# A change to a kernel

A Trainium2 kernel in raw Bass. Each change is traced through the code before it is run; then its result is given, and at the end why.

## The inputs

From the reference program:

~~~python
D_MODEL = 1024
BATCH = 1
SEQ = 256
DEPTH = 1
N_META = 16
EPS = 1e-6
BLOCK = 128
D_RNN = D_MODEL
RG_BLOCKS = 8
RG_BS = D_RNN // RG_BLOCKS
CONV_W = 4
RG_C = 8.0
MLA_HEADS = 16
Q_LORA = 384
KV_LORA = 256
QK_NOPE = 64
QK_ROPE = 32
V_DIM = 64
ROPE_BASE = 10000.0
PEER_HEADS = 8
PEER_NKEYS = 128
PEER_EXPERTS = PEER_NKEYS * PEER_NKEYS
PEER_QDIM = 256
PEER_TOPK = 16
IN_SIZES = (D_RNN, D_RNN, Q_LORA, KV_LORA, QK_ROPE, D_MODEL, D_MODEL)
IN_SPLITS = tuple(int(s) for s in np.cumsum(IN_SIZES)[:-1])
D_IN = int(sum(IN_SIZES))
DEPTH_2 = 2
N_A_LAYERS = DEPTH_2 // 2
N_B_LAYERS = DEPTH_2 - N_A_LAYERS
D_FF = ((8 * D_MODEL // 3) + 127) // 128 * 128
CONV_WIDTH = 31
HEAD_DIM = 128
N_HEADS = D_MODEL // HEAD_DIM
MOBA_BLOCK = 256
MOBA_TOPK = 3
Q_CHUNK = 32
RMS_EPS = 1e-6
LN_EPS = 1e-5
MACARON_WEIGHT = 0.5
NEG_INF = -1e30
_drawn_inputs = setup_inputs
def setup_inputs(seed=0):
    out = dict(first_inputs(seed))
    for name, value in second_inputs(seed + 1).items():
        if name != "x":
            out[name + "_2"] = value
    return out
def setup_inputs(seed=0):
    import zlib
    import numpy as np
    out = dict(_drawn_inputs(seed))
    spreads = {}
    factors = {'norm1_g': 3.36,
     'rg_ba': 8.0,
     'rg_bx': 6.246,
     'q_norm_g': 6.457,
     'kv_norm_g': 6.664,
     'final_g': 4.05,
     'ffn_norm_post_2': 3.606,
     'mix_norm_pre_2': 3.025,
     'mix_norm_post_2': 2.845,
     'conv_ln_b_2': 2.671,
     'kv_norm_2': 4.657,
     'norm2_g': 5.156,
     'conv_b_in_2': 4.89,
     'conv_b_dw_2': 3.556}
    for name, (base, spread) in spreads.items():
        noise = np.random.default_rng([zlib.crc32(name.encode()), seed]).standard_normal(out[name].shape)
        drawn = base * np.exp(spread * noise) if base else spread * noise
        out[name] = __import__('jax').numpy.asarray(drawn.astype(out[name].dtype))
    for name, factor in factors.items():
        out[name] = (out[name] * factor).astype(out[name].dtype)
    return out
~~~

## The kernel

This version passes the check below. Parts that the changes do not touch are left out, as marked.

~~~python
from contextlib import ExitStack
import numpy as np
import concourse.bass as bass
from concourse import mybir
ACT = mybir.ActivationFunctionType
ALU = mybir.AluOpType
AX = mybir.AxisListType
BF16 = mybir.dt.bfloat16
F32 = mybir.dt.float32
F32R = mybir.dt.float32r
I32 = mybir.dt.int32
U32 = mybir.dt.uint32
D = 1024
NC = D // 128
NMETA = 16
NX = 256
T = NMETA + NX
NFF = 22
HEADS1 = 16
NOPE, ROPE, VD = 64, 32, 64
HEADS2 = 8
PH, PK, NKEY = 8, 16, 128
CW, DWW = 4, 31
SLAB = 8
NRAW, NSPLIT = 3, 4
NPE = 4
# ... lines 27 to 32 stand in the diff
LAG = 1
BIG = 1e30
PARAMS = (
    [("g1", NC), ("cw", CW * NC), ("cb", NC), ("ba", NC), ("bx", NC), ("lam", NC), ("gq", 3), ("gkv", 2),
     ("g2", NC), ("gf", NC)]
    + [(f"fpre{i}", NC) for i in range(4)] + [(f"fpost{i}", NC) for i in range(4)]
    + [(f"mpre{i}", NC) for i in range(2)] + [(f"mpost{i}", NC) for i in range(2)]
    + [("bin", 2 * NC), ("bdw", NC), ("lng", NC), ("lnb", NC), ("bout", NC), ("kvn", NC), ("wdw", DWW * NC)]
)
PCOL = {}
_n = 0
for _name, _w in PARAMS:
    PCOL[_name] = _n
    _n += _w
NPAR = _n
def n_tiles():
    block1 = 8 * (2 + 1 + 3 + 8 + 8 + 8 + 8) + 16 + 3 * 16 + 2 * 8 + 2 * 8 + 3 * 64
# ... lines 50 to 53 left out
class Queue:
    def __init__(self, engine, sem):
        self.e, self.sem, self.n, self.seen = engine, sem, 0, {}
    def __call__(self, ins):
        ins.then_inc(self.sem, 1)
# ... lines 59 to 62 left out
    def wait(self, *tokens):
        for sem, value in tokens:
            if value > self.seen.get(id(sem), 0):
                self.seen[id(sem)] = value
                self.e.wait_ge(sem, value)
class Program:
    def __init__(self, nc, stream):
# ... lines 70 to 73 left out
        self.V = Queue(nc.vector, sem("s_dve"))
        self.A = Queue(nc.scalar, sem("s_act"))
        self.P = Queue(nc.tensor, sem("s_pe"))
        self.G = Queue(nc.gpsimd, sem("s_pool"))
        self.S = Queue(nc.sync, sem("s_sp"))
        self.order = []
        self.PS = self.ctx.enter_context(nc.psum_tensor("PS", [128, 8, 512], F32))
        self.free = [[] for _ in range(8)]
        self.cnt = 0
    def sb(self, name, shape, dt=F32, ctx=None, side="left"):
        return (ctx or self.ctx).enter_context(self.nc.sbuf_tensor(name, shape, dt, side=side))
    def load(self, dst, src, queue=None):
        sem = self.sem(f"s_ld{self.cnt}")
        self.cnt += 1
        (queue or self.S).e.dma_start(dst, src).then_inc(sem, 16)
        return (sem, 16)
    def mark(self):
        return [q.last() for q in (self.V, self.A, self.P, self.G)]
    def fence(self, ends=None):
        for q in (self.V, self.A, self.G):
            q.wait(*(ends or self.mark()))
    def bank(self, b):
        assert self.free[b] is not None, b
        self.P.wait(*self.free[b])
        self.free[b] = None
        return self.PS[:, b, :]
    def ring_init(self):
        nc = self.nc
        self.raw = [self.sb(f"raw{i}", [128, SLAB * 128]) for i in range(NRAW)]
        self.whi = [self.sb(f"whi{i}", [128, SLAB * 128], F32R) for i in range(NSPLIT)]
        self.wlo = [self.sb(f"wlo{i}", [128, SLAB * 128], F32R) for i in range(NSPLIT)]
        self.s_raw = [self.sem(f"s_raw{i}") for i in range(NRAW)]
        self.hi_tok, self.lo_tok, self.used = {}, {}, {}
        self.pos, self.ready, self.lo_next, self.share = 0, 0, 0, 0
    def fetch(self, s):
        if s >= NSLAB:
            return
        if s >= NRAW:
            self.S.wait(self.lo_tok[s - NRAW])
        self.S.e.dma_start(self.raw[s % NRAW][:, :], self.stream[s]).then_inc(self.s_raw[s % NRAW], 16)
    def landed(self, s):
        return (self.s_raw[s % NRAW], 16 * (s // NRAW + 1))
    def split_hi(self, s):
        self.A.wait(self.landed(s), *([self.used[s - NSPLIT]] if s >= NSPLIT else []))
        self.hi_tok[s] = self.A(self.nc.scalar.activation(self.whi[s % NSPLIT][:, :], self.raw[s % NRAW][:, :], ACT.Copy))
    def split_lo(self, s):
        hi, lo = self.whi[s % NSPLIT], self.wlo[s % NSPLIT]
# ... lines 121 to 124 left out
    def refill(self):
        while self.ready < NSLAB and (self.ready < NSPLIT or self.ready - NSPLIT in self.used):
            self.split_hi(self.ready)
            self.ready += 1
            while self.lo_next < self.ready - LAG:
                self.split_lo(self.lo_next)
                self.lo_next += 1
        while self.lo_next <= self.pos // SLAB:
            self.split_lo(self.lo_next)
            self.lo_next += 1
        if self.ready == NSLAB:
            while self.lo_next < NSLAB:
                self.split_lo(self.lo_next)
                self.lo_next += 1
    def ahead(self, his=0, los=0):
        for _ in range(his):
            if self.ready < NSLAB and (self.ready < NSPLIT or self.ready - NSPLIT in self.used):
                self.split_hi(self.ready)
                self.ready += 1
        for _ in range(los):
            if self.lo_next < self.ready:
                self.split_lo(self.lo_next)
                self.lo_next += 1
# ... lines 148 to 157 left out
    def tile_end(self, ins):
        if self.pos % SLAB == 0:
            t = self.P(ins)
# ... lines 161 to 163 left out
    def mm(self, out, l, r, start, stop):
        return self.nc.tensor.matmul(out, l, r, start=start, stop=stop, skip_group_check=True)
    def mm3(self, out, l, r, start=True, stop=True):
        self.mm(out, l[0], r[0], start, False)
        self.mm(out, l[0], r[1], False, False)
        return self.mm(out, l[1], r[0], False, stop)
    def wmm(self, out, name, k, c, x, start, stop, want=False):
        w = self.tile(name, k, c)
        ins = self.mm3(out, w, x, start, stop)
        t = self.tile_end(ins)
        if want and t is None:
            t = self.P(ins)
        return t
    def wmm_row(self, outs, name, k, cols, x, after_hi, after_lo, start, stop):
        tiles = []
        for c in cols:
            w = self.tile(name, k, c)
            tiles.append((w, self.pos))
        self.P.wait(after_hi)
        for out, (w, _) in zip(outs, tiles):
            self.mm(out, w[0], x[0], start, False)
            self.mm(out, w[1], x[0], False, False)
        self.P.wait(after_lo)
        toks = []
        for out, (w, end) in zip(outs, tiles):
            ins = self.mm(out, w[0], x[1], False, stop)
            ends_slab = end % SLAB == 0
            toks.append(self.P(ins) if stop or ends_slab else None)
# ... lines 192 to 194 left out
    def act(self, out, in_, func, after=(), **kw):
        self.A.wait(*after)
        return self.A(self.nc.scalar.activation(out, in_, func, **kw))
    def tt(self, out, a, b, op, after=()):
        self.V.wait(*after)
        return self.V(self.nc.vector.tensor_tensor(out, a, b, op))
    def ts(self, out, a, s1, s2, op0, op1=None, after=()):
        self.V.wait(*after)
        if op1 is None:
            return self.V(self.nc.vector.tensor_scalar(out, a, s1, s2, op0))
        return self.V(self.nc.vector.tensor_scalar(out, a, s1, s2, op0, op1))
    def stt(self, out, a, s, b, op0, op1, after=()):
        self.V.wait(*after)
        return self.V(self.nc.vector.scalar_tensor_tensor(out, a, s, b, op0, op1))
    def lo(self, lo, src, hi, after=()):
        return self.tt(lo, src, hi.bitcast(F32), ALU.subtract, after)
    def colsum(self, b, blocks, n):
        return ColSum(self, b, blocks, n)
    def pool_sum(self, c, x, after):
# ... lines 214 to 221 left out
        self.acc_tok = self.pool_add(self.acc, x0, x, [*t0, *after])
    def pool_add(self, out, a, b, after, op=ALU.add):
        self.G.wait(*after)
        return self.G(self.nc.gpsimd.tensor_tensor(out, a, b, op))
    def spread(self, b, col, blocks, after):
        ps = self.bank(b)
        self.P.wait(*after)
        for i, (c0, n) in enumerate(blocks):
            ins = self.mm(ps[:, c0:c0 + n], col[0:n, i:i + 1].broadcast_to([n, 128]), self.ident[0:n, 0:n], i == 0, True)
        self.spread_tok = self.P(ins)
        return self.spread_tok
    def allsum(self, b, n, width=NX):
        return AllSum(self, b, n, width)
    def rstd(self, sums, dim, eps, dst):
        t = self.act(dst, sums.ps, ACT.Sqrt, after=[sums.done(), self.V.last()], scale=1.0 / dim, bias=eps)
        self.free[sums.b] = [t]
        self.V.wait(t)
# ... lines 239 to 250 stand in the diff
            self.rcol_tok = self.V(self.nc.vector.reciprocal(self.rcol[0:n, o + i0:o + i0 + c],
                                                              self.std[0:n, o + i0:o + i0 + c]))
    def scale_split(self, xs, gs, rb, tmps, his, los, after=()):
        toks, late = [], None
        for x, g, tmp, hi, lo in zip(xs, gs, tmps, his, los):
            t = self.stt(tmp, x, g, rb, ALU.mult, ALU.mult, after=after)
            th = self.act(hi, tmp, ACT.Copy, after=[t, *after])
            if late:
                toks.append(self.lo(*late))
            late = (lo, tmp, hi, [th])
        toks.append(self.lo(*late))
        return toks
class AllSum:
    def __init__(self, pr, b, n, width):
        self.pr, self.b, self.n, self.i, self.width = pr, b, n, 0, width
        self.ps = pr.bank(b)[:, 0:width]
    def add(self, x, after, by=None):
        self.pr.P.wait(*after)
        self.ins = self.pr.mm(self.ps, by or self.pr.ones, x, self.i == 0, self.i == self.n - 1)
        self.i += 1
    def done(self):
        assert self.i == self.n
        return self.pr.P(self.ins)
class ColSum:
    def __init__(self, pr, b, blocks, n):
        self.pr, self.b, self.blocks, self.n, self.i = pr, b, blocks, n, 0
        self.ps = pr.bank(b)
    def add(self, x, after, by=None):
        pr = self.pr
        pr.P.wait(*after)
        for j, (c0, n) in enumerate(self.blocks):
            self.ins = pr.mm(self.ps[0:n, j:j + 1], x[:, c0:c0 + n], (by or pr.ones)[:, 0:1],
                             self.i == 0 and j == 0, self.i == self.n - 1)
        self.i += 1
    def done(self):
        assert self.i == self.n
        return self.pr.P(self.ins)
    def spans(self):
        out = []
        for j, (c0, n) in enumerate(self.blocks):
            if out and out[-1][1] == n:
                out[-1] = (out[-1][0] + 1, n, out[-1][2])
            else:
                out.append((1, n, j))
        return out
XB = [(0, 128), (128, 128)]
TB = [(0, 128), (128, 128), (256, 16)]
def build(nc, stream, params, consts, xt, mt, keys, out, stop=None):
    pr = Program(nc, stream)
    V, A, P, G, S = pr.V, pr.A, pr.P, pr.G, pr.S
    sb, act, tt, ts, stt, lo = pr.sb, pr.act, pr.tt, pr.ts, pr.stt, pr.lo
    vec = nc.vector
    H = sb("H", [128, NC, T])
    par = sb("par", [128, PCOL["wdw"]])
    con = sb("con", [128, 128])
    ones = sb("ones", [128, 128])
    pr.ones, pr.ident = ones[:, :], con[:, :]
    pr.std = sb("std", [128, 8])[:, :]
    pr.rcol = sb("rcol", [128, 8])[:, :]
    pr.junk = sb("junk", [128, 1])[:, :]
    pr.acc = sb("acc", [128, NX])[:, :]
    eps6 = sb("eps6", [128, 1])[:, :]
    eps5 = sb("eps5", [128, 1])[:, :]
    half = sb("half", [128, 6 * NC])
    pr.ring_init()
# ... lines 316 to 327 stand in the diff
    for q in (V, A, P):
        q.wait(t_set)
    def finish():
        done = []
        for q, parts in ((S, [(0, 2), (2, 4), (4, 6)]), (A, [(6, 7), (7, 8)])):
            for a, b in parts:
                q.wait(*pr.xtok[a:b])
                done.append(pr.load(out[:, a:b, :], H[:, a:b, NMETA:T], q))
        S.wait(*done)
        return pr.order
    mixed = block1(pr, locals())
    if stop == "mix":
        return finish()
    peer(pr, locals(), mixed)
    if stop == "peer":
        return finish()
    block2(pr, locals(), stop)
    assert stop or pr.pos == n_tiles(), (pr.pos, n_tiles())
    return finish()
def block1(pr, env):
    nc, V, A, P, G, S = pr.nc, pr.V, pr.A, pr.P, pr.G, pr.S
    act, tt, ts, stt, lo = pr.act, pr.tt, pr.ts, pr.stt, pr.lo
    H, X, col, consts, eps6 = env["H"], env["X"], env["col"], env["consts"], env["eps6"]
    vec = nc.vector
    ctx = ExitStack()
    sb = lambda name, shape, dt=F32: pr.sb(name, shape, dt, ctx)
    nh, nl = sb("nh", [128, NC, T], F32R), sb("nl", [128, NC, T], F32R)
    R = sb("R", [128, NC, T])
    XR = sb("XR", [128, NC, CW - 1 + T])
    XC = sb("XC", [128, NC, T])
    kvh, kvl = sb("kvh", [128, 2, T], F32R), sb("kvl", [128, 2, T], F32R)
    qnh, qnl = sb("qnh", [128, 3, NX], F32R), sb("qnl", [128, 3, NX], F32R)
    Kh, Kl = sb("Kh", [128, 4, T], F32R), sb("Kl", [128, 4, T], F32R)
    qs = sb("qs", [128, 2, NX])
    qh, ql = sb("qh", [128, 2, NX], F32R), sb("ql", [128, 2, NX], F32R)
    Vh, Vl = sb("Vh", [128, 3, D], F32R), sb("Vl", [128, 3, D], F32R)
    Sm = sb("Sm", [128, 2, 2, T])
    PTh, PTl = sb("PTh", [128, 768], F32R), sb("PTl", [128, 768], F32R)
    oh, ol = sb("oh", [128, NC, NX], F32R), sb("ol", [128, NC, NX], F32R)
    gate = [sb(f"gate{i}", [128, NC, NX]) for i in range(3)]
    isig = sb("isig", [128, 2, T])
    flat = gate[0][:, :, :].rearrange("p c t -> p (c t)")
# ... lines 370 to 464 stand in the diff
    for m in range(3):
        V.wait(sqt[2 + m])
# ... lines 467 to 489 stand in the diff
        def low(js, toks):
            for (x, g, rb, r, hi, low, to, rt), t in zip(js, toks):
                to.append(lo(low, r, hi, [t]))
        tk = scale(jobs[:2])
        pr.free[4] = [tk[-1]]
        yield
        tq = scale(jobs[2:])
        pr.free[5] = [tq[-1]]
        th, tkr = high(jobs[:2], tk), act(krh, kr[:, 2, :], ACT.Copy, after=[t_krs])
        t_kr.append(tkr)
        yield
        low(jobs[:2], th)
        th = high(jobs[2:], tq)
        t_kr.append(lo(krl, kr[:, 2, :], krh, [tkr]))
        yield
        low(jobs[2:], th)
        yield
    rope_jobs = [(q, dst, src) for dst, src in ((Kh, krh), (Kl, krl)) for q in (64, 96)]
    rope = {}
    def place_rope():
        if rope_jobs:
            q, dst, src = rope_jobs.pop(0)
            G.wait(t_kr[0 if src is krh else 1], G.last())
# ... lines 513 to 519 stand in the diff
    def gates(m):
        xc = (xch[m], xcl[m])
        P.wait(gtok["x", m])
        br, bi = {1: (1, 3), 3: (1, 3), 5: (6, 2), 7: (6, 2)}.get(m, (4, 5))
        ps = pr.bank(br)[:, 0:T]
        tr = pr.wmm(ps, "rg_wa", m, 0, xc, True, True, want=True)
        t = act(R[:, m, :], ps, ACT.Sigmoid, after=[tr, qtok[-1], kvtok[-1]], bias=col("ba", m))
        pr.free[br] = [t]
        ps = pr.bank(bi)[:, 0:T]
        ti = pr.wmm(ps, "rg_wx", m, 0, xc, True, True, want=True)
        gtok["pe", m] = ti
        wait = [ti] + ([gtok["ix", m - 2]] if m >= 2 else [])
        ti = act(isig[:, m % 2, :], ps, ACT.Sigmoid, after=wait, bias=col("bx", m))
        pr.free[bi] = [ti]
        G.wait(ti, gtok["x", m], G.last())
        gtok["ix", m] = G(nc.gpsimd.tensor_tensor(XC[:, m, :], XC[:, m, :], isig[:, m % 2, :], ALU.mult))
        gtok["r", m] = t
    def split_xc(m):
        wait = [gtok["c", m]] + ([gtok["pe", m - 4]] if m in (4, 5) else [])
        th = act(xch[m], XC[:, m, :], ACT.Copy, after=wait)
        gtok["x", m] = lo(xcl[m], XC[:, m, :], xch[m], [th, *wait])
    ktok, qtk, s_done = {}, {}, {}
    def project_k(h):
        b = 3 if h else 7
        ps = pr.bank(b)[:, 0:T]
        for k in range(2):
            P.wait(kvtok[k])
            t = pr.wmm(ps, "ukv_k", k, h // 2, kvn[k], k == 0, k == 1, want=k == 1)
        for j in range(2):
            s = (h + j) % 4
            wait = [t] + ([s_done[h + j - 4]] if h + j >= 4 else [])
            th = act(Kh[0:64, s, :], ps[64 * j:64 * j + 64, :], ACT.Copy, after=wait)
            ktok[h + j] = lo(Kl[0:64, s, :], ps[64 * j:64 * j + 64, :], Kh[0:64, s, :], [th, *wait])
        pr.free[b] = [ktok[h + 1]]
    def project_q(h):
        b = 2 if h > 1 else 7
        ps = pr.bank(b)[:, 0:NX]
        for k in range(3):
            P.wait(qtok[k])
            t = pr.wmm(ps, "uq", k, h, qn[k], k == 0, k == 2, want=k == 2)
        wait = [s_done[h - 2]] if h >= 2 else []
        t = tt(qs[:, h % 2, :], ps, qtab[:, :], ALU.mult, after=[t, t_qt, *([qtk[h - 2]] if h >= 2 else [])])
        pr.free[b] = [t]
        qtk["s"] = t, wait
    def split_q(h):
        t, wait = qtk["s"]
        th = act(qh[:, h % 2, :], qs[:, h % 2, :], ACT.Copy, after=[t, *wait])
        qtk[h] = lo(ql[:, h % 2, :], qs[:, h % 2, :], qh[:, h % 2, :], [th, *wait])
    for m in range(NC):
# ... lines 569 to 577 left out
        for k in range(CW - 1):
            t = stt(XC[:, m, :], XR[:, m, k:k + T], col("cw", k * NC + m), XC[:, m, :], ALU.mult, ALU.add,
# ... lines 580 to 594 left out
    def project_v(g):
        for k in range(2):
            w = pr.tile("ukv_v", k, 4 * g, 4)
            for i, (c0, n) in enumerate(TB):
                if k == 0:
                    vt["ps", i, g] = pr.bank(vbank[i, g])
                x = kvn[k]
                ins = pr.mm3(vt["ps", i, g][0:n, :], (x[0][:, c0:c0 + n], x[1][:, c0:c0 + n]), w, k == 0, k == 1)
            t = pr.tile_end(ins) or P(ins)
# ... lines 604 to 615 left out
        for _ in range(n):
# ... lines 617 to 630 left out
    def scores(h):
        P.wait(qtk[h], ktok[h], rope["t"])
        for i in range(2):
# ... lines 634 to 636 left out
            ins = pr.mm3(ps, (qh[:, h % 2, c], ql[:, h % 2, c]), (Kh[:, h % 4, 0:n], Kl[:, h % 4, 0:n]))
            s_done[h, i] = P(ins)
        s_done[h] = s_done[h, 1]
    def softmax(h):
        out = []
        wait = [ptok["T", h - 2]] if h >= 2 else []
        for i in range(2):
            n, s = seen[i], Sm[:, h % 2, i, 0:seen[i]]
            mn, sm, rc = (small[:, 8 * (2 * (h % 2) + i) + j:8 * (2 * (h % 2) + i) + j + 1] for j in range(3))
            V.wait(s_done[h, i], t_mk, *wait)
# ... lines 647 to 656 left out
    def transposes(h):
        P.wait(ptok["p", h, 0], ptok["p", h, 1], t_sm0)
# ... lines 659 to 665 left out
        wait = [t] + ([ptok["O", h - 1]] if h else [])
        b = act(PTh[0:16, 640:768], b3[0:16, 256:384], ACT.Copy, after=wait)
        a = act(PTh[:, 0:512], b6, ACT.Copy)
        pr.free[3] = [lo(PTl[0:16, 640:768], b3[0:16, 256:384], PTh[0:16, 640:768], [b, *wait])]
        ptok["PT", h] = lo(PTl[:, 0:512], b6, PTh[:, 0:512], [a])
        pr.free[6] = [ptok["PT", h]]
    def outputs(h):
        ps = pr.bank(7)
        P.wait(ptok["PT", h], vt["v"], t_sm0)
        c = slice(128 * (h // 2), 128 * (h // 2) + 128)
        for j, n in enumerate((128, 128, 16)):
            k = slice(256 * j, 256 * j + 256)
            ins = pr.mm3(ps[:, 0:256], (Vh[0:n, j, c], Vl[0:n, j, c]), (PTh[0:n, k], PTl[0:n, k]), j == 0, j == 2)
# ... lines 679 to 681 left out
        th = act(oh[r, h // 2, :], ps[r, 0:256], ACT.Copy, after=[t])
        ptok["o", h] = lo(ol[r, h // 2, :], ps[r, 0:256], oh[r, h // 2, :], [th])
        pr.free[7] = [ptok["o", h]]
    def rnn(h):
        A.wait(t_ls)
        if h < NC:
            m = h
            tt_ = act(XR[:, m, 0:T], R[:, m, :], ACT.Tanh, after=[gtok["r", m], gtok["c", m]], scale=ls[:, 9, m:m + 1])
            ta = act(R[:, m, :], R[:, m, :], ACT.Exp, after=[tt_], scale=ls[:, 8, m:m + 1])
# ... lines 691 to 747 left out
        for _ in fns:
# ... lines 749 to 754 left out
        ps = pr.bank(b)[:, 0:NX]
# ... lines 756 to 759 left out
        pr.free[b] = [t]
        t = tt(gate[0][:, m, :], gate[0][:, m, :], XR[:, m, NMETA:T], ALU.mult, after=[gtk[0, m // 2], gtok["h"]])
        th = act(nh[:, m, 0:NX], gate[0][:, m, :], ACT.Copy, after=[t, last_n1])
# ... lines 763 to 770 left out
        ps = pr.bank(b)[:, 0:NX]
# ... lines 772 to 775 left out
        pr.free[b] = [t]
        t = tt(gate[1][:, m, :], gate[1][:, m, :], gate[2][:, m, :], ALU.add, after=[t])
        th = act(oh[:, m, :], gate[1][:, m, :], ACT.Copy, after=[t, att_read])
# ... lines 779 to 782 left out
class PreNorm:
    def __init__(self, pr, Z, sq, sets, eps, carried=False, zg=None):
        self.pr, self.Z, self.sq, self.sets, self.eps, self.carried, self.zg = pr, Z, sq, sets, eps, carried, zg
        self.toks = [[] for _ in sets]
        self.htoks = [[] for _ in sets]
        self.sqt = []
    def chunk(self, c, zt):
        pr, Z = self.pr, self.Z
        for i, (g, hi, lo) in enumerate(self.sets[:1]):
            self.split(i, c, zt)
        kw = {"scale": self.zg[c]} if self.zg else {}
        after = [zt] + ([pr.ysum_tok] if self.carried and not self.zg else [])
# ... lines 795 to 797 left out
    def split(self, i, c, zt):
        pr, Z = self.pr, self.Z
        g, hi, lo = self.sets[i]
        th = pr.act(hi[:, c, :], Z[c], ACT.Copy, after=[zt], scale=g[c])
        self.htoks[i].append(th)
        self.toks[i].append(pr.stt(lo[:, c, :], Z[c], g[c], hi[:, c, :].bitcast(F32), ALU.mult, ALU.subtract, after=[th]))
    def sums(self, rbs, col=False):
        pr, last = self.pr, NC - 1
# ... lines 806 to 808 left out
        cs = pr.allsum(6, len(parts))
# ... lines 810 to 817 left out
        pr.acc_read = pr.P.last()
        return t
def peer(pr, env, mixed):
    nc, V, A, P, G, S = pr.nc, pr.V, pr.A, pr.P, pr.G, pr.S
    act, tt, ts, stt, lo = pr.act, pr.tt, pr.ts, pr.stt, pr.lo
    X, col, consts, eps6, keys = env["X"], env["col"], env["consts"], env["eps6"], env["keys"]
    vec = nc.vector
    NU = 2 * PH
    HK = NKEY // 2
# ... lines 827 to 835 left out
    nh = pr.sb("n2h", [128, NC, NX], F32R, n2ctx)
    nl = pr.sb("n2l", [128, NC, NX], F32R, n2ctx)
# ... lines 838 to 846 left out
    rb = pr.sb("rb", [128, NX], F32, wq, side="right")[:, :]
# ... lines 848 to 875 left out
    for m in range(NC):
        b = (m + 4) % 6
        ps = pr.bank(b)[:, 0:NX]
# ... lines 879 to 881 left out
        xt = tt(X[m], X[m], ps, ALU.add, after=[t])
        pr.free[b] = [xt]
# ... lines 884 to 896 left out
    pr.ahead(los=1)
    par, half = env["par"], env["half"]
# ... lines 899 to 901 left out
    pr.gains_tok = G(nc.gpsimd.tensor_tensor(half[:, 5 * NC:6 * NC], at_gain("bout"), at_gain("mpost0"), ALU.mult))
# ... lines 903 to 905 left out
    def scale(c):
        gps = nc.gpsimd
        G.wait(rt, pr.acc_read)
        t = G(gps.tensor_scalar(sqs[:, c, :], X[c], g2[c], None, ALU.mult))
        G.wait(t)
        t = G(gps.tensor_tensor(sqs[:, c, :], sqs[:, c, :], rb, ALU.mult))
        th = act(nh[:, c, :], sqs[:, c, :], ACT.Copy, after=[t])
        G.wait(th)
        n2tok.append(G(gps.tensor_tensor(nl[:, c, :], sqs[:, c, :], nh[:, c, :].bitcast(F32), ALU.subtract)))
    tok = {}
    jobs = []
    def stage1(a, m):
        us = [m, PH + m]
        t = {}
        for u in us:
            V.wait(tok["sc", a, m])
# ... lines 922 to 926 left out
        for j, u in enumerate(us):
            V.wait(tok.get(("rep", j), t[u]))
# ... lines 929 to 936 left out
    def stage2():
# ... lines 938 to 964 left out
        ta = act(gs[:, :, :], gs[:, :, :], ACT.Exp, after=[t])
# ... lines 966 to 971 left out
        V.wait(ta)
# ... lines 973 to 999 left out
    def key_scores(i):
        a, m = order_a[i]
        bank = 5 + i % 3
        ps = pr.bank(bank)[:, 0:256]
        P.wait(qt[i])
        for blk in range(2):
            c = slice(128 * blk, 128 * blk + 128)
            ins = pr.mm3(ps[:, c], (q2h[:, i % 2, c], q2l[:, i % 2, c]), (kh[:, a, :], kl[:, a, :]))
# ... lines 1008 to 1012 left out
        pr.free[bank] = [t]
        tok["sc", a, m] = t
    made = {}
    def queries(first, count):
# ... lines 1017 to 1019 left out
        for k in range(NC):
            done = pr.wmm_row(pss, "wq", k, cols, xg[k], pre.htoks[0][k], pre.toks[0][k], k == 0, k == NC - 1)
# ... lines 1022 to 1025 left out
    def split_query(i):
        b, ps, t = made[i]
        wait = [t] + ([qt["s", i - 2]] if i >= 2 else [])
        th = act(q2h[:, i % 2, :], ps, ACT.Copy, after=wait)
        qt[i] = lo(q2l[:, i % 2, :], ps, q2h[:, i % 2, :], [th, *wait])
        pr.free[b] = [qt[i]]
    pr.share = SHARE
    QFIRST = 4
    for _ in queries(0, QFIRST):
        rt = pre.sums(rb, col=True)
        A.wait(pr.rcol_tok)
# ... lines 1037 to 1040 left out
        for _ in queries(i, 1):
            pass
        for _ in range(2 if scored + 2 < i else 1):
# ... lines 1044 to 1048 left out
        for _ in range(NBG if i > QFIRST else 0):
# ... lines 1050 to 1058 left out
    def gather_routes():
        t = V(vec.tensor_copy(io3, io128.unsqueeze(2).broadcast_to([128, NKEY, TG])))
        P.wait(tok["i"], tok["gs"])
        for a, src in enumerate((iab[0], iab[1], gs)):
# ... lines 1063 to 1069 left out
            else:
                r = hot.rearrange("p u j a -> p (u j a)")
                V.wait(t, tok["i"])
# ... lines 1073 to 1084 left out
    def coefs(half, ohA, ohB):
        i0 = half * HK
# ... lines 1087 to 1108 left out
        for g in range(NG):
# ... lines 1110 to 1115 left out
            for x in range(TG):
                for p in range(3):
                    ins = pr.mm(ps[:, HK * x:HK * x + HK], ohA[s][:, :, x], ohB[s][p][:, :, x], p == 0 and x == 0, p == 2)
# ... lines 1119 to 1130 left out
    def split_coef(e):
        if e >= NKEY:
            return
        wait = [vt[e - NCF]] if e >= NCF else [u_end, tok["act"]] if e else []
        th = act(ch[e % NCF][:, :], chunk(e), ACT.Copy, after=wait)
        ct[e] = lo(cl[e % NCF][:, :], chunk(e), ch[e % NCF][:, :], [th, *wait])
    P.wait(*n2tok)
    for e in range(NKEY):
        if e == HK:
# ... lines 1140 to 1142 left out
            A.wait(tok["T", 0], tok["T", 1], tok["T", 2])
            V.wait(tok["T", 0], tok["T", 1], tok["T", 2])
            cgen = coefs(0, [part(s * NKEY, NKEY) for s in range(2)],
                         [[part(2 * NKEY + (3 * s + p) * HK, HK) for p in range(3)] for s in range(2)])
        if e == TAIL:
# ... lines 1148 to 1150 left out
            A.wait(tok["C"], tok["coef"])
# ... lines 1152 to 1154 left out
        ps = pr.bank(b)[:, 0:NX]
        for k in range(NC):
            t = pr.wmm(ps, "uT", k, e, n2[k], k == 0, k == NC - 1, want=k == NC - 1)
        if e == 0:
            key_scores(2 * PH - 1)
            wq_end = [q.last() for q in (V, A, P)]
            A.wait(*wq_end)
            V.wait(*wq_end)
        t = act(chunk(e), ps, ACT.Gelu_apprx_tanh, after=[t, *n2tok[-1:]])
        pr.free[b] = [t]
# ... lines 1165 to 1178 left out
    A.wait(tok["coef"])
# ... lines 1180 to 1183 left out
    for e in range(NKEY):
        if e == HK - NCF:
            for _ in cgen:
                pass
            A.wait(tok["coef"])
            V.wait(tok["coef"])
        P.wait(ct[e])
        for m in range(NC):
            if e == 0 and m % 2 == 0:
                pr.bank(m // 2)
            t = pr.wmm(pss[m], "v", e, m, (ch[e % NCF][:, :], cl[e % NCF][:, :]), e == 0 and m % 2 == 0, e == NKEY - 1,
                       want=m == NC - 1 or e == NKEY - 1)
# ... lines 1196 to 1205 left out
    A.wait(pr.gains_tok)
    pr.xtok = []
# ... lines 1208 to 1215 left out
def block2(pr, env, stop):
    nc, V, A, P, G, S = pr.nc, pr.V, pr.A, pr.P, pr.G, pr.S
    act, tt, ts, stt, lo = pr.act, pr.tt, pr.ts, pr.stt, pr.lo
    X, col, consts, eps6, eps5, half = env["X"], env["col"], env["consts"], env["eps6"], env["eps5"], env["half"]
    vec = nc.vector
    ctx = ExitStack()
    nh = pr.sb("bnh", [128, NC, NX], F32R, ctx)
    nl = pr.sb("bnl", [128, NC, NX], F32R, ctx)
    F = pr.sb("F", [128, NC, NX], F32, ctx)
# ... lines 1225 to 1228 left out
    wdw = pr.sb("wdw", [128, DWW * NC], F32, ctx)[:, :]
    t_wdw = pr.load(wdw, env["params"][:, PCOL["wdw"]:NPAR])
    pr.ysum = pr.sb("ysum", [128, NX], F32, ctx)[:, :]
    pr.epsilons = pr.sb("epsilons", [128, 128], F32, ctx)[:, :]
# ... lines 1233 to 1237 left out
    def restore(p):
        V.wait(pr.std_tok)
        t = V(vec.reciprocal(rs, rp))
        for c in range(NC):
            after = [t, p.sqt[c], *(toks[c] for toks in p.toks)]
            if p.zg:
                G.wait(*after)
                after = [G(nc.gpsimd.tensor_scalar(X[c], X[c], p.zg[c], None, ALU.mult))]
            pr.xtok[c] = pr.pool_add(X[c], X[c], rs, after, ALU.mult)
    def groups(p, name, ms, x, bank0, nb, on_done, first=4, tick=lambda: None, func=None, col=False,
               off=0, late=None, final_std=False, lag=0):
        ms = list(ms)
        bank = lambda i: bank0 + (i + off) % nb
# ... lines 1251 to 1254 left out
        for i in range(first, len(ms) + 1):
            if i == first + lag:
                rt = p.sums(rbs, col)
                if final_std:
                    cs = pr.allsum(7, 1)
# ... lines 1260 to 1276 left out
    def post_norm(gain, x, xtok, weights, kx, follow, bias=None, row=None, begun=None):
        before = [P.last(), V.last()]
# ... lines 1279 to 1284 left out
        for m in range(NC):
# ... lines 1286 to 1296 left out
            kw = {"bias": bias[m]} if bias else {}
# ... lines 1298 to 1300 left out
            kw = {"bias": half[:, 5 * NC + m:5 * NC + m + 1]} if bias else {}
            t = act(F[:, m, :], ps, ACT.Identity if bias else ACT.Copy, after=[t, *before], scale=gain[m], **kw)
            pr.free[b] = [t]
        cs = pr.allsum(6, 2)
# ... lines 1305 to 1307 left out
        pr.ahead(los=1)
        if follow:
            pr.ysum_tok = pr.pool_add(pr.ysum, pr.acc, sq[:, NC - 1, :], [pr.acc_tok, ts_])
            rt = pr.std_tok = act(rp, cs.ps, ACT.Sqrt, after=[cs.done(), V.last()], scale=1.0 / D, bias=eps6)
# ... lines 1312 to 1314 left out
        pr.acc_read = rt
        pr.ahead(his=1)
# ... lines 1317 to 1347 left out
        pr.ysum_tok = t
    def ffn(i, p, follow):
# ... lines 1350 to 1356 left out
        htok, ended = {}, {}
        def on_done(m, ps, b, t, rt):
            j, up = m % NFF, m >= NFF
            s = j % 3
            if not up:
                wait = [ended["g", j - 3], ended["h", j - 3]] if j >= 3 else []
                t = tt(gsc[:, s, :], ps, rbs, ALU.mult, after=[t, rt, *wait])
# ... lines 1364 to 1366 left out
            wait = [ended["hi", j - 3], htok[j - 3]] if j >= 3 else []
            t = tt(hf[:, s, :], ps, rbs, ALU.mult, after=[t, rt, *wait])
# ... lines 1369 to 1384 left out
    def conv(p, follow):
# ... lines 1386 to 1399 left out
        A.wait(t_wdw)
# ... lines 1401 to 1403 left out
        G.wait(t_w)
        A.wait(t)
        st, wt, dg, dgused = {}, {}, {}, {}
        whf = wh[:, :].bitcast(F32)
        def diagonals(i):
# ... lines 1409 to 1412 left out
            th = act(dgh[:, s, :], pr.ident, ACT.Copy, after=wait, scale=whf[:, j:j + 1])
            G.wait(*wait)
# ... lines 1415 to 1441 left out
        def on_done(m, ps, b, t, rt):
            c, g = m % NC, m >= NC
            s = c % 2
            if g:
                wait = [st["g", c - 2]] if c >= 2 else []
                t = tt(ga[:, s, 0, :], ps, rbs, ALU.mult, after=[t, rt, *wait])
                pr.free[b] = [t]
                wait = [st["u", c - 2]] if c >= 2 else []
                st["g", c] = act(sg[:, s, :], ga[:, s, 0, :], ACT.Sigmoid, after=[t, *wait], bias=col("bin", m))
# ... lines 1451 to 1461 left out
        pr.share = CSHARE
        groups(p, "cin", [m for c in range(NC) for m in (NC + c, c)], n, 0, 6, on_done, tick=tick, func=ACT.Sigmoid)
        pr.share = 0
# ... lines 1465 to 1539 left out
        pr.ahead(los=1)
        t2, t1 = sums[1].done(), sums[0].done()
        pr.acc_read = t2
        var = F[:, NC - 1, :]
        t = act(m0, sums[0].ps, ACT.Square, after=[t1, V.last()], scale=1.0 / D)
        t = stt(var, sums[1].ps, 1.0 / D, m0, ALU.mult, ALU.subtract, after=[t, t2])
        pr.free[7] = [t]
# ... lines 1547 to 1551 left out
        rt = V(vec.reciprocal(var, var))
# ... lines 1553 to 1562 left out
        pr.free[6] = [less[-1]]
# ... lines 1564 to 1570 left out
    def attention(p, follow):
        ac = ExitStack()
        kvh, kvl = kv["h"], kv["l"]
# ... lines 1574 to 1581 left out
        bias = pr.sb("abias", [128, HEADS2, 384], F32, ac)
        Sm = pr.sb("aSm", [128, 2, 384], F32, ac)
        PTh = pr.sb("aPTh", [128, 2, 512], F32R, ac)
        PTl = pr.sb("aPTl", [128, 2, 512], F32R, ac)
# ... lines 1586 to 1593 left out
        def k_done(m, ps, b, t, rt):
            wait = [ktok[m - 4]] if m >= 4 else []
            t = tt(ks[:, m % 4, :], ps, rbs, ALU.mult, after=[t, rt, *wait])
# ... lines 1597 to 1607 left out
        A.wait(t_rc)
        V.wait(t_rc)
        vb = [(i, g) for i in range(2) for g in range(2)]
        ps = {ig: pr.bank(2 + j) for j, ig in enumerate(vb)}
# ... lines 1612 to 1643 left out
        def split_q(h):
# ... lines 1645 to 1648 left out
            th = act(qh[:, h % 2, :], qs[:, h % 2, :], ACT.Copy, after=[t, *wait])
            qt[h] = lo(ql[:, h % 2, :], qs[:, h % 2, :], qh[:, h % 2, :], [th, *wait])
# ... lines 1651 to 1675 left out
        def transposes(h):
# ... lines 1677 to 1685 left out
            th = act(PTh[:, h % 2, 128:512], ps[:, 0:384], ACT.Copy, after=wait)
            tk["PT", h] = lo(PTl[:, h % 2, 128:512], ps[:, 0:384], PTh[:, h % 2, 128:512], [th, *wait])
# ... lines 1688 to 1737 left out
    pr.share = 0
# ... lines 1739 to 1741 left out
    A.wait(t)
# ... lines 1743 to 1768 left out
    xr, gr, cq, ckv, kr, g_rnn, g_att = np.split(w_in, cuts, axis=1)
# ... lines 1770 to 1816 left out
    scale = f((NOPE + ROPE) ** -0.5)
    qtab = -scale * np.concatenate([np.ones((NOPE, T), f), cos, sin])[:, NMETA:]
    q = np.arange(NX).reshape(2, 128).T[:, :, None] + NMETA
    mask1 = np.where(np.arange(T)[None, None, :] <= q, 0.0, BIG).astype(f)
# ... lines 1821 to 1826 left out
        "mask1": mask1, "alibi": alibi.astype(f), "iota": np.tile(np.arange(NKEY, dtype=f), (128, 1)),
# ... lines 1828 to 1840 left out
    consts = {k: given(f"c_{k}", v) for k, v in constants().items()}
    params = given("params", lay_params(a))
    xt = given("xt", chunks(a["x"][0]))
# ... lines 1844 to 1851 left out
~~~

## The check

Each version is built for the chip and then run in the instruction-level simulator with its race detector on. The run must end, and the outputs must be finite and agree with the reference within bounds. A version can fail by a data race, a semaphore race, a deadlock, NaN or inf, wrong values, a read of memory that it has not written, or a refusal by the build. The simulator fills memory that was never written with NaN and refuses most reads of bytes that still belong to an earlier tile.

## Change 1, to the kernel above

~~~diff
--- before.py
+++ after.py
@@ -27,6 +27,7 @@
 NBG = 2
 SHARE = 3
 LATE = 4
+WARM = 12
 CSHARE = 3
 FIN = (1, 4)
 TAP_IN, TAP_PE = 0.27, 0.8
@@ -239,12 +240,12 @@
         return self.V(self.nc.vector.reciprocal(dst, dst))
     def ready_for(self, func):
         self.act(self.junk, self.ones[:, 0:1], func, after=[self.A.last()])
-    def rstd_col(self, cs, dim, eps, o=0):
+    def rstd_col(self, cs, dim, eps=None, o=0):
         self.V.wait(self.spread_tok)
         t = cs.done()
         for c, n, i0 in cs.spans():
-            ta = self.act(self.std[0:n, o + i0:o + i0 + c], cs.ps[0:n, i0:i0 + c], ACT.Sqrt, after=[t], scale=1.0 / dim,
-                          bias=eps[0:n, :])
+            kw = {} if eps is None else {"bias": eps[0:n, :]}
+            ta = self.act(self.std[0:n, o + i0:o + i0 + c], cs.ps[0:n, i0:i0 + c], ACT.Sqrt, after=[t], scale=1.0 / dim, **kw)
         self.free[cs.b] = [ta]
         for c, n, i0 in cs.spans():
             self.V.wait(ta)
@@ -316,12 +317,14 @@
     X = [H[:, c, NMETA:T] for c in range(NC)]
     col = lambda name, c: par[:, PCOL[name] + c:PCOL[name] + c + 1]
     pr.spread_tok = pr.acc_read = pr.ysum_tok = P.last()
-    t_x = [pr.load(H[:, 2 * i:2 * i + 2, NMETA:T], xt[:, 2 * i:2 * i + 2, :]) for i in range(4)]
+    t_par = pr.load(par[:, :], params[:, 0:PCOL["wdw"]], A)
     t_m = pr.load(H[:, :, 0:NMETA], mt, A)
-    t_par = pr.load(par[:, :], params[:, 0:PCOL["wdw"]], A)
-    t_con = pr.load(con[:, :], consts["ident"], A)
-    for s in range(NRAW):
-        pr.fetch(s)
+    t_x = []
+    for i in range(4):
+        t_x.append(pr.load(H[:, 2 * i:2 * i + 2, NMETA:T], xt[:, 2 * i:2 * i + 2, :]))
+        if i in (0, 1, 3):
+            pr.fetch(i - i // 2)
+    t_con = pr.load(con[:, :], consts["ident"])
     V(vec.memset(ones[:, :], 1.0))
     V(vec.memset(eps6, 1e-6))
     t_set = V(vec.memset(eps5, 1e-5))
@@ -370,95 +373,126 @@
     ckv = flat[:, 0:2 * T].rearrange("p (c t) -> p c t", c=2)
     cq = flat[:, 2 * T:2 * T + 3 * NX].rearrange("p (c t) -> p c t", c=3)
     kr = gate[1][0:32, :, :].rearrange("p c t -> p (c t)")[:, 0:3 * T].rearrange("p (c t) -> p c t", c=3)
+    flat2 = gate[2][:, :, :].rearrange("p c t -> p (c t)")
+    lat = [flat2[:, m * T:(m + 1) * T] for m in range(2)] + [flat2[:, 2 * T + m * NX:2 * T + (m + 1) * NX] for m in range(3)]
+    var = flat2[:, 2 * T + 3 * NX:3 * T + 3 * NX]
     krh, krl = Vh[0:32, 2, 0:T], Vl[0:32, 2, 0:T]
     at_xc = [0, T, D, D + T, 0, T, D - T, 2 * D - T]
     xch, xcl = ([v[:, :, :].rearrange("p c t -> p (c t)")[:, o:o + T] for o in at_xc] for v in (Vh, Vl))
     small = sb("small", [128, 64])
+    lateps = sb("lateps", [128, 2])
     ls = sb("ls", [128, 10, NC])
     qtab = sb("qtab", [128, NX])
     ktab = sb("ktab", [64, T])
     mask = sb("mask", [128, 2, T])
-    t_qt = pr.load(qtab[:, :], consts["qtab"], A)
-    t_kt = pr.load(ktab[:, :], consts["ktab"], A)
-    t_mk = pr.load(mask[:, :, :], consts["mask1"], A)
-    pr.ready_for(ACT.Sqrt)
-    cs = pr.allsum(6, NC, T)
-    V.wait(env["t_m"])
-    A.wait(env["t_m"])
-    for c in range(NC):
-        if c % 2:
-            t = tt(R[:, c, :], H[:, c, :], H[:, c, :], ALU.mult, after=[env["t_x"][c // 2]])
-        else:
-            t = act(R[:, c, :], H[:, c, :], ACT.Square, after=[env["t_x"][c // 2]])
-        cs.add(R[:, c, :], [t])
-    for q in (V, A, P):
-        q.wait(env["t_con"], env["t_par"])
-    pr.refill()
-    rb = isig[:, 0, :]
-    rt = pr.rstd(cs, D, eps6, rb)
-    ntok = pr.scale_split([H[:, c, :] for c in range(NC)], [col("g1", c) for c in range(NC)], rb,
-                          [R[:, c, :] for c in range(NC)], [nh[:, c, :] for c in range(NC)],
-                          [nl[:, c, :] for c in range(NC)], after=[rt])
-    n1 = [(nh[:, c, :], nl[:, c, :]) for c in range(NC)]
-    n1x = [(nh[:, c, NMETA:T], nl[:, c, NMETA:T]) for c in range(NC)]
+    t_qt = pr.load(qtab[:, :], consts["qtab"])
+    t_kt = pr.load(ktab[:, :], consts["ktab"])
+    t_mk = pr.load(mask[:, :, :], consts["mask1"])
+    G(nc.gpsimd.memset(lateps[:, 0:1], 2e-6))
+    P.wait(G(nc.gpsimd.memset(lateps[:, 1:2], 3e-6)))
+    for v in (PTh, PTl):
+        G(nc.gpsimd.memset(v[0:NMETA, 512:640].bitcast(F32), 0.0))
+    t_sm0 = G(nc.gpsimd.memset(Sm[:, :, 0, NMETA + 128:NX], 0.0))
+    ps = pr.bank(7)
+    for _ in range(WARM):
+        ins = pr.mm(ps[:, 0:128], pr.ones, pr.ones, True, True)
+    pr.free[7] = [P(ins)]
+    pr.ready_for(ACT.Exp)
+    for q in (V, A, G):
+        q.wait(env["t_par"], env["t_m"])
+    g1 = [col("g1", c) for c in range(NC)]
     lam = env["par"][:, PCOL["lam"]:PCOL["lam"] + NC]
     def on_pool(out, a, b, op0, op1=None, s2=None):
         G.wait(G.last())
         if isinstance(b, float):
             return G(nc.gpsimd.tensor_scalar(out, a, b, s2, op0, op1) if op1 else nc.gpsimd.tensor_scalar(out, a, b, None, op0))
         return G(nc.gpsimd.tensor_tensor(out, a, b, op0))
-    for v in (PTh, PTl):
-        G(nc.gpsimd.memset(v[0:NMETA, 512:640].bitcast(F32), 0.0))
-    t_sm0 = G(nc.gpsimd.memset(Sm[:, :, 0, NMETA + 128:NX], 0.0))
-    G.wait(env["t_par"])
+    def log_sigmoid(t):
+        G.wait(t)
+        on_pool(ls[:, 5, :], ls[:, 2, :], ls[:, 4, :], ALU.mult)
+        on_pool(ls[:, 6, :], ls[:, 5, :], ls[:, 5, :], ALU.mult)
+        on_pool(ls[:, 7, :], ls[:, 6, :], 1.0 / 19, ALU.mult, ALU.add, 1.0 / 17)
+        for n in (15, 13, 11, 9, 7, 5, 3, 1):
+            on_pool(ls[:, 7, :], ls[:, 7, :], ls[:, 6, :], ALU.mult)
+            on_pool(ls[:, 7, :], ls[:, 7, :], 1.0 / n, ALU.add)
+        on_pool(ls[:, 7, :], ls[:, 7, :], ls[:, 5, :], ALU.mult)
+        on_pool(ls[:, 7, :], ls[:, 7, :], -2.0, ALU.mult)
+        on_pool(ls[:, 8, :], ls[:, 7, :], ls[:, 0, :], ALU.add)
+        on_pool(ls[:, 9, :], ls[:, 8, :], -8.0, ALU.mult)
+        return on_pool(ls[:, 8, :], ls[:, 8, :], 8.0, ALU.mult)
     on_pool(ls[:, 0, :], lam, 0.0, ALU.min)
     on_pool(ls[:, 1, :], lam, 0.0, ALU.max)
-    t = on_pool(ls[:, 1, :], ls[:, 0, :], ls[:, 1, :], ALU.subtract)
-    t = act(ls[:, 2, :], ls[:, 1, :], ACT.Exp, after=[t])
+    t_abs = on_pool(ls[:, 1, :], ls[:, 0, :], ls[:, 1, :], ALU.subtract)
+    htok, sqtok = [], []
+    for c in range(NC):
+        th = act(nh[:, c, :], H[:, c, :], ACT.Copy, after=[env["t_x"][c // 2]], scale=g1[c])
+        htok.append(stt(nl[:, c, :], H[:, c, :], g1[c], nh[:, c, :].bitcast(F32), ALU.mult, ALU.subtract, after=[th]))
+        sqtok.append(pr.pool_add(XC[:, c, :], H[:, c, :], H[:, c, :], [env["t_x"][c // 2]], ALU.mult))
+        if c % 2:
+            pr.ahead(1, 1)
+    n1 = [(nh[:, c, :], nl[:, c, :]) for c in range(NC)]
+    n1x = [(nh[:, c, NMETA:T], nl[:, c, NMETA:T]) for c in range(NC)]
+    G.wait(act(ls[:, 2, :], ls[:, 1, :], ACT.Exp, after=[t_abs]))
+    t_2e = on_pool(ls[:, 3, :], ls[:, 2, :], 2.0, ALU.add)
     pr.ready_for(ACT.Sqrt)
-    G.wait(t)
-    t = on_pool(ls[:, 3, :], ls[:, 2, :], 2.0, ALU.add)
-    V.wait(t)
-    t = V(vec.reciprocal(ls[:, 4, :], ls[:, 3, :]))
-    G.wait(t)
-    on_pool(ls[:, 5, :], ls[:, 2, :], ls[:, 4, :], ALU.mult)
-    on_pool(ls[:, 6, :], ls[:, 5, :], ls[:, 5, :], ALU.mult)
-    on_pool(ls[:, 7, :], ls[:, 6, :], 1.0 / 19, ALU.mult, ALU.add, 1.0 / 17)
-    for n in (15, 13, 11, 9, 7, 5, 3, 1):
-        on_pool(ls[:, 7, :], ls[:, 7, :], ls[:, 6, :], ALU.mult)
-        on_pool(ls[:, 7, :], ls[:, 7, :], 1.0 / n, ALU.add)
-    on_pool(ls[:, 7, :], ls[:, 7, :], ls[:, 5, :], ALU.mult)
-    on_pool(ls[:, 7, :], ls[:, 7, :], -2.0, ALU.mult)
-    on_pool(ls[:, 8, :], ls[:, 7, :], ls[:, 0, :], ALU.add)
-    on_pool(ls[:, 9, :], ls[:, 8, :], -8.0, ALU.mult)
-    t_ls = on_pool(ls[:, 8, :], ls[:, 8, :], 8.0, ALU.mult)
     first = [("ckv", 0, 0), ("ckv", 1, 1), ("kr", 0, 2), ("cq", 0, 3), ("cq", 1, 4), ("cq", 2, 5)]
     banks = [pr.bank(b) for _, _, b in first]
     done = {}
+    cs = pr.allsum(6, NC, T)
     for k in range(NC):
-        P.wait(ntok[k])
+        P.wait(htok[k])
         for name, m, b in first:
             x, n = (n1x[k], NX) if name == "cq" else (n1[k], T)
             done[b] = pr.wmm(banks[b][:, 0:n], name, k, m, x, k == 0, k == NC - 1, want=k == NC - 1)
+        for c in range(2 * k - 4, 2 * k - 2):
+            if 0 <= c < NC:
+                cs.add(XC[:, c, :], [sqtok[c]])
+    std, rb = isig[:, 1, :], isig[:, 0, :]
+    t = act(std, cs.ps, ACT.Sqrt, after=[cs.done()], scale=1.0 / D, bias=eps6)
+    pr.free[6] = [t]
+    V.wait(t, t_2e)
+    rt = V(vec.reciprocal(rb, std))
+    t_ie = V(vec.reciprocal(ls[:, 4, :], ls[:, 3, :]))
+    t_var = pr.pool_add(var, std, std, [t], ALU.mult)
+    gain = [G(nc.gpsimd.tensor_scalar(R[:, c, :], H[:, c, :], g1[c], None, ALU.mult)) for c in range(NC)]
+    scaled = [pr.pool_add(R[:, c, :], R[:, c, :], rb, [gain[c], rt], ALU.mult) for c in range(NC)]
+    t_ls = log_sigmoid(t_ie)
+    ntok, raw_read = [], []
+    def split_n1(cs):
+        for c in cs:
+            th = act(nh[:, c, :], R[:, c, :], ACT.Copy, after=[scaled[c], raw_read[c]])
+            ntok.append(lo(nl[:, c, :], R[:, c, :], nh[:, c, :], [th]))
     def project_xr(m):
         b = (2, 0, 6)[m % 3]
         ps = pr.bank(b)[:, 0:T]
         for k in range(NC):
-            t = pr.wmm(ps, "xr", k, m, n1[k], k == 0, k == NC - 1, want=k == NC - 1)
-        t_x = act(XR[:, m, CW - 1:], ps, ACT.Copy, after=[t])
-        t = act(XC[:, m, :], ps, ACT.Identity, after=[t], scale=col("cw", (CW - 1) * NC + m), bias=col("cb", m))
+            if m == 1:
+                split_n1([k])
+            if m:
+                P.wait(ntok[k])
+            t = pr.wmm(ps, "xr", k, m, n1[k], k == 0, k == NC - 1, want=not m or k == NC - 1)
+            if not m:
+                raw_read.append(t)
+        if m:
+            act(XR[:, m, CW - 1:], ps, ACT.Copy, after=[t])
+            x = ps
+        else:
+            x = XR[:, m, CW - 1:]
+            t = tt(x, ps, rb, ALU.mult, after=[t, rt])
+        t = act(XC[:, m, :], x, ACT.Identity, after=[t], scale=col("cw", (CW - 1) * NC + m), bias=col("cb", m))
         pr.free[b] = [t]
         return t
     sqt = {}
     for m in range(2):
-        sqt[m] = act(R[:, m, :], banks[m][:, 0:T], ACT.Square, after=[done[m], ntok[-1]])
+        sqt[m] = act(lat[m], banks[m][:, 0:T], ACT.Square, after=[done[m]])
     for m in range(3):
-        sqt[2 + m] = act(R[:, 2 + m, 0:NX], banks[3 + m][:, 0:NX], ACT.Square, after=[done[3 + m]])
+        sqt[2 + m] = act(lat[2 + m], banks[3 + m][:, 0:NX], ACT.Square, after=[done[3 + m]])
     V.wait(t_kt)
     t = tt(kr[:, 0, :], banks[2][0:32, 0:T], ktab[0:32, :], ALU.mult, after=[done[2]])
     t = tt(kr[:, 1, :], banks[2][32:64, 0:T], ktab[32:64, :], ALU.mult)
     pr.free[2] = [t]
-    t_krs = tt(kr[:, 2, :], kr[:, 0, :], kr[:, 1, :], ALU.add, after=[t])
+    t = tt(kr[:, 2, :], kr[:, 0, :], kr[:, 1, :], ALU.add, after=[t])
+    t_krs = tt(kr[:, 2, :], kr[:, 2, :], rb[0:32, :], ALU.mult, after=[t, rt])
     for m in range(2):
         V.wait(sqt[m])
         pr.free[m] = [V(vec.tensor_copy(ckv[:, m, :], banks[m][:, 0:T]))]
@@ -467,23 +501,26 @@
         t = V(vec.tensor_copy(cq[:, m, :], banks[3 + m][:, 0:NX]))
         pr.free[3 + m] = [t]
     t_xr = {0: project_xr(0)}
-    kvs, qsum = pr.colsum(6, TB, 2), pr.colsum(7, XB, 3)
+    kvs, qsum = pr.colsum(6, TB, 3), pr.colsum(7, XB, 4)
     for m in range(2):
-        kvs.add(R[:, m, :], [sqt[m]])
+        kvs.add(lat[m], [sqt[m]])
     for m in range(3):
-        qsum.add(R[:, 2 + m, 0:NX], [sqt[2 + m]])
-    pr.rstd_col(kvs, 256, eps6)
+        qsum.add(lat[2 + m], [sqt[2 + m]])
+    kvs.add(var, [t_var], by=lateps[:, 0:1])
+    qsum.add(var[:, NMETA:T], [t_var], by=lateps[:, 1:2])
+    pr.rstd_col(kvs, 256)
     t_kvr = pr.rcol_tok
-    pr.rstd_col(qsum, 384, eps6, 3)
+    pr.rstd_col(qsum, 384, o=3)
     pr.ready_for(ACT.Sigmoid)
     t_qr = pr.rcol_tok
     kvtok, qtok, t_kr = [], [], []
     def latents():
+        P.wait(env["t_con"])
         rkv = pr.spread(4, pr.rcol[:, 0:3], TB, [t_kvr])
         rq = pr.spread(5, pr.rcol[:, 3:5], XB, [t_qr])
-        jobs = [(ckv[:, m, :], col("gkv", m), pr.PS[:, 4, 0:T], R[:, m, :], kvh[:, m, :], kvl[:, m, :], kvtok, rkv)
+        jobs = [(ckv[:, m, :], col("gkv", m), pr.PS[:, 4, 0:T], lat[m], kvh[:, m, :], kvl[:, m, :], kvtok, rkv)
                 for m in range(2)]
-        jobs += [(cq[:, m, :], col("gq", m), pr.PS[:, 5, 0:NX], R[:, 2 + m, 0:NX], qnh[:, m, :], qnl[:, m, :], qtok, rq)
+        jobs += [(cq[:, m, :], col("gq", m), pr.PS[:, 5, 0:NX], lat[2 + m], qnh[:, m, :], qnl[:, m, :], qtok, rq)
                  for m in range(3)]
         scale = lambda js: [stt(r, x, g, rb, ALU.mult, ALU.mult, after=[rt]) for x, g, rb, r, hi, low, to, rt in js]
         high = lambda js, toks: [act(job[4], job[3], ACT.Copy, after=[t]) for job, t in zip(js, toks)]
@@ -513,7 +550,6 @@
             rope["t"] = G(nc.gpsimd.tensor_copy(dst[q:q + 32, :, :], src.bitcast(F32).unsqueeze(1).broadcast_to([32, 4, T])))
     kvn = [(kvh[:, m, :], kvl[:, m, :]) for m in range(2)]
     qn = [(qnh[:, m, :], qnl[:, m, :]) for m in range(3)]
-    V.wait(ntok[-1])
     t_pad = V(vec.memset(XR[:, :, 0:CW - 1], 0.0))
     gtok = {}
     GLAG = 4
~~~

### Trace

1. The hunks, in diff order.
 - New constant `WARM = 12`.
 - `rstd_col` gets `eps=None`. The bias is then omitted and the square root runs with scale only.
 - Loads: `t_par` and `t_m` go on A. The four `t_x` loads interleave with `fetch(0..2)` on S, and `t_con` goes last on S.
 - block1 setup: `lat` and `var` in gate[2]; `lateps`; 12 warm matmuls in bank 7; table loads on S; Pool memsets earlier.
 - The norm becomes late. `nh`/`nl` hold H·g1, squares go to XC on Pool, and the first six projections use raw operands. Sums go to bank 6 inside the k loop. `std`/`rb` sit in isig, R is scaled on Pool, and nh/nl are rewritten during `project_xr(1)`.
 - `kr` is multiplied by `rb`; XR chunk 0 is scaled by V.
 - colsums on banks 6 and 7 take one more addend each, with `by=lateps`.
 - `latents` waits for `t_con`; `V.wait(ntok[-1])` is removed before the pad memset.

2. Fetch indices: i=0 gives 0, i=1 gives 1-0=1, i=3 gives 3-1=2. Three slabs, once each, matching NRAW=3.

3. Who orders `par`, `con` and `ones` now? V, A and G wait on `t_par` and `t_m` before using `col`. P does not read `par`. `ident` is first read by `spread`, behind `P.wait(env["t_con"])`; the later read on A in `diagonals` comes after P tokens that follow that wait. The warm matmuls read `ones`, covered by `P.wait(t_set)`, a later count on the same V semaphore.

4. Bank 7: `ps = pr.bank(7)`, 12 matmuls to columns 0:128, `free[7] = [P(ins)]`. `colsum(7, ...)` takes it afterwards. Closed.

5. Space in gate[2]: 8·256 = 2048 columns. `lat` takes 2·272 + 3·256 = 1312, and `var` runs 1312 to 1584. Inside, no overlap.

6. Arithmetic of the late epsilon. `var` is std², equal on all 128 partitions. kv: 128·2e-6·var/256 = 1e-6·var. q: 128·3e-6·var/384 = 1e-6·var. For a raw latent y, y/sqrt(mean y² + eps·var) equals the old normalised value. The counts 3 and 4 match 2+1 and 3+1 additions. `lateps` is written by two Pool memsets, and P waits on the second; its completion needs all cores, each of which did its share of the first.

7. The sum loop, `range(2 * k - 4, 2 * k - 2)`. k=0,1: negative, skipped. k=2: chunks 0,1. k=3: 2,3. k=4: 4,5. k=5: 6,7. k=6,7: at 8 or above, skipped. All 8 are added, so the assert in `done()` holds. The last addition is issued after k=5, but `cs.done()` is called only after k=7.

8. What does that do to the P semaphore? `done()` is `return self.pr.P(self.ins)`, and `Queue.__call__` puts `ins.then_inc(self.sem, 1)` on the instruction stored earlier. Its return is in left-out lines, but tokens are (sem, value) with a running `self.n`. Thus the increment sits on the chunk-7 addition, while the number given out is that of the call.

9. Count it. Each k uses 6 tiles, a slab is 8. Tile 36 ends k=5, then come the additions for 6 and 7. Tile 40 (fourth of k=6) ends slab 4: `if self.pos % SLAB == 0: t = self.P(ins)`. Tiles 43 to 48 (k=7) get tokens, 43 to 47 by `want` and 48 as the end of its slab. With n0 the count after tile 32:
 - values handed out: tile 40 n0+1, `done[0]` n0+2, ..., `done[5]` n0+7, `cs.done()` n0+8;
 - increments as they happen: chunk-7 addition n0+1, tile 40 n0+2, tile 43 n0+3, ..., tile 48 n0+8.
 The Trainium skill's TensorE page says matmuls start and complete in program order, so every run has this order. Tokens n0+1 to n0+7 are each met one increment too early.

10. Do the early `done[b]` tokens do harm? A first issues the Sqrt into `std` with `after=[cs.done()]`, value n0+8, reached only when tile 48 is finished. The squares from banks 0 to 5 come later on A. V waits on that Sqrt before copying the banks. Those are covered.

11. The token of tile 40 is different. It is the release of slab 4, which lies in `whi[0]`/`wlo[0]`. `split_hi(8)` waits `self.used[s - NSPLIT]` = used[4], value n0+1, and writes `whi[8 % 4]` = `whi[0]`. The increment that meets it is the chunk-7 addition, issued before tiles 37 to 40. P still has those four tiles of slab 4 to read from `whi[0]`, 12 matmuls, so A may overwrite weights in use.

12. Is `split_hi(8)` issued before the Sqrt, whose n0+8 would hide the error? The four `ahead(1, 1)` calls bring `ready` to 4. Slab ends at tiles 8, 16, 24 and 32 then allow slabs 4, 5, 6 and 7, and tile 40 allows 8 by `while self.ready < NSLAB and (... self.ready - NSPLIT in self.used)`. The tail of `tile_end` is left out, but `refill` needs a caller in the tile path: only four slabs are split beforehand, and the loop consumes six before the Sqrt. With the release recorded at the slab end, slab 8 is split on A ahead of the Sqrt.

13. Can another wait order it? `landed(8)` depends on `fetch(8)`, which waits `lo_tok[5]`. `split_lo(5)` becomes issuable at tile 24 under LAG=1, and its data need nothing from tiles 37 to 40. `hi_tok` orders A and V only. Earlier P tokens have smaller values. Nothing printed orders A's write after P's reads.

14. Did the old form have this? There the whole sum ran before any weight tile, and `rstd` called `sums.done()` with no P token between. The two colsums still call `done()` in the order of their last instructions with no token between, so their counts stay right.

15. Remaining reuse. XC squares are read by P before `project_xr(0)` writes XC, through the P token and V. The rewrite of nh/nl waits `raw_read[c]` and `scaled[c]`. `rb` and `std` in isig are later overwritten on A, which has waited for all `scaled` tokens and for the chunk-0 multiply. The pad memset writes XR columns 0:3, untouched by the scaling.

16. Weighing. The arithmetic and new buffers hold. The shifted P count releases slab 4 before tiles 37 to 40 are read, and A's write to `whi[0]` is unordered with those matmuls. The increments all come from one in-order engine, so a conflict in SBUF is the likelier report than a semaphore race. Damaged weights could also give wrong values, but the race should be met first. The left-out tail of `tile_end` is the main uncertainty.

Verdict before the run: it fails with a data race (chance of passing: 9 in 100).

### Result

The version failed with a data race.

~~~text
RaceCondition: Single-core race (core 0)
WRITE(whi0) without proper synchronization with prior op READ(whi0) which is PE instruction #130, but this WRITE is only synchronized with PE instructions through #128.
Prior Instruction I-335 :  PE Matmult out=[dt.float32@PS_set:[[4096, 128], [1, 272]]] in=[dt.float32r@nl_set+1632:[[2176, 128], [1, 272]], dt.float32r@whi0_set+512:[[1024, 128], [1, 128]]] start_tensor_calc=False stop_tensor_calc=False tile_size=(128, 128) tile_position=(0, 0) 
Current Instruction I-348 : ACT Activation wait:S[s_pe]>=6 out=[dt.float32r@whi0_set:[[1024, 128], [1, 1024]]] in=[dt.float32@raw2_set:[[1024, 128], [1, 1024]], 0, 1, 0] func=ActivationFunctionType.Copy  update:S[s_act]++1
~~~

## Trying a fix

Steps 8, 9 and 11 found this fault. PE instruction #130 is a matmul of tile 37 reading `whi0`; I-348 is `split_hi(8)`, whose `s_pe` wait for 6 is met by #128, the chunk-7 addition. The repair must take the sum's token at that addition.

~~~diff
--- before.py
+++ after.py
@@ -448,6 +448,8 @@
             if 0 <= c < NC:
                 cs.add(XC[:, c, :], [sqtok[c]])
+                if c == NC - 1:
+                    t_sum = cs.done()
     std, rb = isig[:, 1, :], isig[:, 0, :]
-    t = act(std, cs.ps, ACT.Sqrt, after=[cs.done()], scale=1.0 / D, bias=eps6)
+    t = act(std, cs.ps, ACT.Sqrt, after=[t_sum], scale=1.0 / D, bias=eps6)
     pr.free[6] = [t]
     V.wait(t, t_2e)
~~~

The sum now takes count 6 and tile 40 takes count 7, so `split_hi(8)` waits for the whole slab. The eight `done[b]` and release tokens regain their own increments. The Sqrt no longer waits for tile 48, but it reads only bank 6, and the later bank reads wait on `done[b]`. The remaining risk is a second fault, in the late scaling or in left-out lines over gate[2], that this race hid. Chance of passing: 77 in 100.

The patched version passed the check.

The run passed, which bears out the order of the counts; the patched version was not run on a chip. The patch cures the fault and gives up nothing of the change. Step 9 and the code correct "The eight `done[b]` and release tokens" to seven, since tile 48's release is `done[5]`. "The repair must take" is too strong: the last addition could also follow k=7. The late increment in both `done()` methods stays.

## Why change 1 failed

A number given out of issue order on a queue can be met by another instruction's increment: this rule comes from the code, where `then_inc` goes on a stored instruction while the value comes from the running count. The TensorE page's in-order completion makes the early increment certain. A chip would be exposed too: nothing orders A's write after those reads (not run). Before the change, `pr.rstd` called `done()` before any weight tile, so no token came between.

The trace in hindsight. Steps 7 to 13 decided it, step 9 above all. One number is false: step 11, "to read from `whi[0]`, 12 matmuls". `mm3` uses `l[0]` twice and `l[1]` once, so 8 of the 12 read `whi[0]`, and the other 4 read `wlo[0]`. Step 10 is also loose in "squares from banks 0 to 5": bank 2 has no square. V multiplies it by `ktab`, after `V.wait(t, t_2e)` on the Sqrt, so the step's conclusion stands.

Step 12 rested on the left-out tail of `tile_end`, inferred from the need for a refill. The first result bears that out: the A write came with the slab release's value as its only order against P. Step 14 is right that the colsums keep their counts; the only token taken between `qsum`'s last addition and its `done()` is that of `kvs`, whose increment sits on an earlier matmul, so the two counts come in issue order. The patched version passed with them unchanged.

To carry over. When other work on the same engine is moved between an instruction and the call that attaches its semaphore increment, count the increments in issue order against the values handed out. Look first at buffer releases whose tokens fall in that gap.
